# A change to a kernel

A Trainium2 kernel in Tile for eight cores. Each change is traced through the code before it is run; then its result is given, and at the end why.

## The inputs

From the reference program:

~~~python
D_MODEL = 1024
BATCH = 1
SEQ = 512
DEPTH = 2
D_ATTN = 512
ATTN_HEADS = 4
ATTN_QK_DIM = 64
ATTN_V_DIM = 128
Q_BLOCK = 128
REL_BUCKETS = 32
REL_MAX_DISTANCE = 128
SUBLN_EPS = 1e-5
D_HYENA = 512
HYENA_ORDER = 2
HYENA_SHORT_CONV = 3
N_DIRS = 2
FILTER_BANDS = 16
FILTER_EMB = 2 * FILTER_BANDS + 1
FILTER_WIDTH = 64
FAST_DECAY_PCT = 0.3
SLOW_DECAY_PCT = 1.5
DECAY_TARGET = 1e-2
NORM_EPS = 1e-6
FILTER_CH = N_DIRS * HYENA_ORDER * D_HYENA
W_IN_COLS = 4 * D_ATTN + 4 * D_HYENA + 2 * D_MODEL
kernel_name = "hybrid_diffattn_hyena_encoder"
_drawn_inputs = setup_float32
def setup_float32(seed: int = 0) -> dict:
    key = jax.random.key(0)
    ks = jax.random.split(key, 26)
    def nrm(k, shape, s):
        return jax.random.normal(k, shape, jnp.float32) * s
    deltas0 = jnp.linspace(math.log(FAST_DECAY_PCT) / DECAY_TARGET,
                           math.log(SLOW_DECAY_PCT) / DECAY_TARGET, FILTER_CH, dtype=jnp.float32)
    return {
        "x": nrm(ks[0], (BATCH, SEQ, D_MODEL), 1.0),
        "rel_bias": nrm(ks[1], (REL_BUCKETS, ATTN_HEADS), 0.1),
        "pre_norm": 1.0 + nrm(ks[2], (DEPTH, D_MODEL), 0.02),
        "post_norm": 1.0 + nrm(ks[3], (DEPTH, D_MODEL), 0.02),
        "w_in": nrm(ks[4], (DEPTH, D_MODEL, W_IN_COLS), D_MODEL ** -0.5),
        "lam_q1": nrm(ks[5], (DEPTH, ATTN_QK_DIM), 0.1),
        "lam_k1": nrm(ks[6], (DEPTH, ATTN_QK_DIM), 0.1),
        "lam_q2": nrm(ks[7], (DEPTH, ATTN_QK_DIM), 0.1),
        "lam_k2": nrm(ks[8], (DEPTH, ATTN_QK_DIM), 0.1),
        "subln": 1.0 + nrm(ks[9], (DEPTH, ATTN_V_DIM), 0.02),
        "conv_w": nrm(ks[10], (DEPTH, HYENA_SHORT_CONV, 3 * D_HYENA), HYENA_SHORT_CONV ** -0.5),
        "conv_b": nrm(ks[11], (DEPTH, 3 * D_HYENA), 0.02),
        "flt_w1": nrm(ks[12], (DEPTH, FILTER_EMB, FILTER_WIDTH), FILTER_EMB ** -0.5),
        "flt_b1": nrm(ks[13], (DEPTH, FILTER_WIDTH), 0.1),
        "flt_w2": nrm(ks[14], (DEPTH, FILTER_WIDTH, FILTER_WIDTH), FILTER_WIDTH ** -0.5),
        "flt_b2": nrm(ks[15], (DEPTH, FILTER_WIDTH), 0.1),
        "flt_w3": nrm(ks[16], (DEPTH, FILTER_WIDTH, FILTER_WIDTH), FILTER_WIDTH ** -0.5),
        "flt_b3": nrm(ks[17], (DEPTH, FILTER_WIDTH), 0.1),
        "flt_freq": 1.0 + nrm(ks[18], (DEPTH, FILTER_WIDTH), 0.01),
        "flt_w_out": nrm(ks[19], (DEPTH, FILTER_WIDTH, FILTER_CH), 0.1 * FILTER_WIDTH ** -0.5),
        "flt_deltas": deltas0[None, :] + nrm(ks[20], (DEPTH, FILTER_CH), 0.01),
        "flt_bias": nrm(ks[21], (DEPTH, HYENA_ORDER, D_HYENA), 0.1),
        "w_pa": nrm(ks[22], (DEPTH, D_ATTN, D_MODEL), D_ATTN ** -0.5),
        "w_ph": nrm(ks[23], (DEPTH, D_HYENA, D_MODEL), D_HYENA ** -0.5),
        "w_out": nrm(ks[24], (DEPTH, D_MODEL, D_MODEL), D_MODEL ** -0.5),
    }
def setup_float32(seed=0):
    import zlib
    import numpy as np
    out = dict(_drawn_inputs(seed))
    spreads = {}
    factors = {'conv_b': 6.763, 'flt_b1': 3.741, 'flt_b2': 2.896, 'flt_b3': 2.667, 'flt_freq': 8.0}
    for name, (base, spread) in spreads.items():
        noise = np.random.default_rng([zlib.crc32(name.encode()), seed]).standard_normal(out[name].shape)
        drawn = base * np.exp(spread * noise) if base else spread * noise
        out[name] = __import__('jax').numpy.asarray(drawn.astype(out[name].dtype))
    for name, factor in factors.items():
        out[name] = (out[name] * factor).astype(out[name].dtype)
    return out
def setup_inputs():
    return {k: jnp.asarray(v).astype(jnp.bfloat16) for k, v in setup_float32(0).items()}
~~~

## The kernel

This version passes the check below. Lines that stand in the diff are not repeated here, as marked.

~~~python
import contextlib
import math
import numpy as np
import ml_dtypes
import concourse.bass as bass
from concourse import mybir, masks
AF = mybir.ActivationFunctionType
ALU = mybir.AluOpType
BF = mybir.dt.bfloat16
F32 = mybir.dt.float32
GROUPS = [list(range(8))]
S, D, L = 512, 1024, 2
NORM_EPS, SUBLN_EPS = 1e-6, 1e-5
def input_shard_spec():
    return {"x": (None, ("core_a", "core_b", "hbm"), None)}
def _bucket(rel):
    n = abs(rel)
    if n < 8:
        b = n
    else:
        b = 8 + sum(n >= t for t in (12, 16, 23, 32, 46, 64, 91))
    return b + (16 if rel > 0 else 0)
def _tables():
    bf = ml_dtypes.bfloat16
    i = np.arange(512, dtype=np.float64)
    th1 = np.pi * np.outer(i, 2 * i + 1) / 1024.0
    th2 = np.pi * np.outer(2 * i + 1, 2 * i + 1) / 2048.0
    cs1 = np.stack([np.cos(th1), np.sin(th1)]) / 512.0
    cs2 = np.stack([np.cos(th2), np.sin(th2)])
    def lay(a):
        return np.ascontiguousarray(a.reshape(2, 4, 128, 512).transpose(2, 0, 1, 3).reshape(128, 4096)).astype(bf)
    t = np.linspace(0.0, 1.0, S, dtype=np.float32)
    f = np.linspace(1e-4, 15, 16, dtype=np.float32)
    ang = (np.float32(2.0 * math.pi) * np.arange(S, dtype=np.float32)[:, None] * f[None, :] / np.float32(S)).astype(np.float32)
    z = np.concatenate([t[:, None], np.cos(ang), -np.sin(ang)], axis=1).astype(np.float32)
    zt = np.ascontiguousarray(z.reshape(8, 64, 33).transpose(0, 2, 1))
    cst = np.zeros((8, 128, 6), np.float32)
    cst[:, :, 0:4] = -t.reshape(4, 128).T
    for r in range(8):
        cst[r, :, 4 + r % 2] = 1.0
    oh = np.zeros((32, 1024), np.float32)
    for j in range(1023):
        oh[_bucket(j - 511), j] = 1.0
    return lay(cs1), lay(cs2), zt, cst, oh.astype(bf), np.concatenate([np.eye(128), np.eye(128)[:, ::-1]], axis=1).astype(bf)
def kernel(tc, ins, outs):
    with contextlib.ExitStack() as es:
        _body(tc, ins, outs, es)
def _body(tc, ins, outs, es):
    nc = tc.nc
    cs1_np, cs2_np, zt_np, cst_np, oh_np, id_np = _tables()
    cs1_d = nc.inline_tensor(cs1_np, name="cs1_tab")
    cs2_d = nc.inline_tensor(cs2_np, name="cs2_tab")
    zt_d = nc.inline_tensor(zt_np, name="zt_tab")
    cst_d = nc.inline_tensor(cst_np, name="cst_tab")
    oh_d = nc.inline_tensor(oh_np, name="oh_tab")
    id_d = nc.inline_tensor(id_np, name="id_tab")
    g_d = nc.dram_tensor("g_scratch", [1024], BF)
    x_in, w_in, out = ins["x"], ins["w_in"], outs[0]
    E = mybir.EngineType
    C = es.enter_context(tc.sbuf_pool(name="const", bufs=1))
    W = es.enter_context(tc.sbuf_pool(name="work", bufs=1))
    P = es.enter_context(tc.psum_pool(name="ps", bufs=1))
    V, A, T, G = nc.vector, nc.scalar, nc.tensor, nc.gpsimd
    def ct(shape, dt, name, tag=None):
        return C.tile(shape, dt, name=name, tag=tag or name)
    def wt(shape, dt, name, bufs=None):
        return W.tile(shape, dt, name=name, tag={"og": "thz", "m2": "c2"}.get(name, name), bufs=bufs)
    def pt(tag, shape=(128, 512), dt=F32):
        return P.tile(list(shape), dt, name="ps_" + tag, tag=tag, bufs={"mm": 3, "att": 2, "hy": 2, "sm": 1}[tag])
    def bc(ap, axis, n):
        a = ap.unsqueeze(axis)
        shp = list(a.shape)
        shp[axis] = n
        return a.broadcast_to(shp)
    def after(dma, ins_):
        tc.add_manual_dep(dma.ins, ins_.ins.name, mybir.DependencyInfo(mybir.DependencyClass.Sync, mybir.DependencyReason.DATA), reason="order of the loads")
    pid = nc.sync.partition_id()
    es.enter_context(tc.manual_schedule(engines={E.PE, E.Activation, E.DVE, E.SP}))
    x_rows = ct([64, D], BF, "x_rows")
    nc.sync.dma_start(out=x_rows[:], in_=x_in[0])
# ... lines 81 to 95 stand in the diff
            return nc.sync.dma_start(out=t[:], in_=v[:, :, bass.ds(c0, n)])
        tv = t[:].rearrange("p k (j c) -> p k j c", j=nsec)
        c00, off = c0
        v = v[:, :, c00:c00 + 512 * nsec].rearrange("p k (j c) -> p k j c", j=nsec)
        for j in range(nsec):
# ... lines 101 to 112 stand in the diff
            go(lambda: wsec(d[what], l, (c00, pid * 64), 64, 2))
        elif what == "v":
            d["v"] = ct([128, 8, 128], BF, f"w_v{l}")
            go(lambda: wsec(d["v"], l, (pid // 2) * 128 + 1024, 128, 1))
        elif what == "za":
            d["za"] = ct([128, 8, 512], BF, f"w_za{l}")
            v = w_in[l].rearrange("(k p) c -> p k c", p=128)
            for i in range(4):
                go(lambda: nc.sync.dma_start(out=d["za"][:, 2 * i:2 * i + 2], in_=v[:, 2 * i:2 * i + 2, 1536:2048]))
        elif what in ("ga", "gh"):
            d[what] = ct([128, 8, 128], BF, f"w_{what}{l}", tag=f"w_{what}")
            go(lambda: wsec(d[what], l, pid * 128 + (4096 if what == "ga" else 5120), 128, 1))
        elif what in ("pa", "ph", "wo"):
            n = 8 if what == "wo" else 4
            src = ins[{"pa": "w_pa", "ph": "w_ph", "wo": "w_out"}[what]][l].rearrange("(k p) c -> p k c", p=128)
            d[what] = ct([128, n, D], BF, f"w_{what}{l}", tag=f"w_{what}" if what in ("wo", "ph") else None)
            for k in range(n):
                go(lambda: nc.sync.dma_start(out=d[what][:, k], in_=src[:, k]))
    load_w(0, "hA")
    rowsB = ct([64, 192], BF, "rowsB")
    G.memset(rowsB[:], 0.0)
    fw2 = ct([128, 64], BF, "fw2")
    nc.sync.dma_start(out=fw2[:], in_=ins["flt_w2"].rearrange("l k w -> (l k) w"))
    fw3 = ct([128, 64], BF, "fw3")
    nc.sync.dma_start(out=fw3[:], in_=ins["flt_w3"].rearrange("l k w -> (l k) w"))
    cwv = ins["conv_w"].rearrange("l t (j c) -> (l t) j c", j=3)
# ... lines 139 to 150 stand in the diff
    cbv2 = ins["conv_b"].rearrange("(o l) (j c) -> o l j c", j=3, o=1)
    for l in range(L):
        nc.sync.dma_start(out=cbr[:, l], in_=cbv2[:, l, 0:2, bass.ds(pid * 64, 64)])
# ... lines 154 to 168 stand in the diff
    V.memset(ones_n[:], 1.0 / 1024.0)
    eps_n = ct([128, 1], F32, "eps_n")
    V.memset(eps_n[:], NORM_EPS)
    ones_s = ct([128, 128], BF, "ones_s")
# ... lines 173 to 178 stand in the diff
    V.memset(eps_n16[:], 16.0 * NORM_EPS)
    eps_s = ct([128, 1], F32, "eps_s")
    V.memset(eps_s[:], SUBLN_EPS)
    ub = []
    for l in range(L):
        u = ct([128, 514], BF, f"ub{l}")
        V.memset(u[:, 0:1], 0.0)
        V.memset(u[:, 513:514], 0.0)
        ub.append(u)
    fbd = []
    for j in range(2):
        b = ct([128, 128], F32, f"fbd{j}")
        V.memset(b[:], 0.0)
        fbd.append(b)
    def dummy(n, ps=None):
        ps = ps or pt("mm")
        for _ in range(n):
            T.matmul(ps[:], lhsT=warm[:, 0:128], rhs=warm[:], start=True, stop=True)
    dummy(4)
    xT = ct([128, 8, 64], F32, "xT")
    px = pt("mm", (128, 8, 64), BF)
    for k in range(8):
        T.transpose(px[:, k, :], x_rows[:, k * 128:(k + 1) * 128], ident[0:64, 0:64])
# ... lines 202 to 211 stand in the diff
        return colsB[:, 8 + 8 * l:16 + 8 * l]
    def norm_sum(lhsT, rhss, n):
        ps = pt("sm", (128, n))
        k = len(rhss)
        for i, rhs in enumerate(rhss):
            T.matmul(ps[:], lhsT=lhsT, rhs=rhs, start=(i == 0), stop=(i == k - 1))
        return ps
    def rstd(ps, n, eps, name):
        ln = wt([128, n], F32, name + "_ln")
        A.activation(ln[:], ps[:], AF.Ln, bias=eps[:])
        r = wt([128, n], F32, name + "_r")
        A.activation(r[:], ln[:], AF.Exp, scale=-0.5)
        return r
    def xgain(l):
        xg = wt([128, 8, 64], F32, "xg")
        V.tensor_tensor(xg[:], xT[:], bc(pre_g(l), 2, 64), op=ALU.mult)
        return xg
    hps = [[ct([128, 2, 8, 64], BF, f"hT{l}_{i}", tag=f"hT{i}") for i in range(4)] for l in range(L)]
    hown = [ct([128, 8, 64], BF, f"hown{l}") for l in range(L)]
    def send_h(l, xg, r):
        h, hp = hown[l], hps[l]
        for i in range(4):
            hi = V.tensor_tensor(h[:, 2 * i:2 * i + 2], xg[:, 2 * i:2 * i + 2], bc(r[:], 1, 2), op=ALU.mult)
        with tc.collective(replica_groups=GROUPS, shared_outs=[t[:] for t in hp], sems=4, stream=f"h{l}") as cc:
            incs = []
            for i in range(4):
                incs.append(cc.remote_dma_broadcast_einops(
                    hp[i][:], h[:, 2 * i:2 * i + 2],
                    remote_sem=cc.sems[i], repeat="R p k t -> S p k R t"))
            for i in range(4):
                cc.wait_inc(cc.sems[i], incs[i], acquire=[hp[i][:]])
        return hi
    def a2a(dst, src, stream):
        with tc.collective(replica_groups=GROUPS, shared_outs=[dst[:]], sems=1, stream=stream) as cc:
# ... lines 246 to 267 stand in the diff
    MAGIC = 12582912.0
    a_prev = zt
    for j in range(3):
        ps = pt("sm", (128, 64))
        lhs = f1 if j == 0 else fbd[j - 1]
        T.matmul(ps[:], lhsT=lhs[:], rhs=a_prev[:], start=True, stop=True)
        u = wt([128, 64], F32, "mlp_u", 2)
        V.tensor_scalar(u[:], ps[:], fs[:, 0:1], fb[:, j:j + 1], op0=ALU.mult, op1=ALU.add)
        k = wt([128, 64], F32, "mlp_k")
        V.tensor_scalar(k[:], u[:], MAGIC, MAGIC, op0=ALU.add, op1=ALU.subtract)
        fr = wt([128, 64], F32, "mlp_f")
        V.tensor_tensor(fr[:], u[:], k[:], op=ALU.subtract)
        a = wt([128, 64], BF if j == 2 else F32, f"mlp_a{j}")
        last_sin = A.activation(a[:], fr[:], AF.Sin, scale=6.283185)
        a_prev = a
        dummy(3)
    a3 = ct([128, 8, 64], BF, "a3")
    with tc.collective(replica_groups=GROUPS, shared_outs=[a3[:]], sems=1, stream="a3") as cc:
        inc = cc.remote_dma_broadcast_einops(a3[:], a_prev[:], remote_sem=cc.sems[0], repeat="R p f -> S p R f")
        cc.wait_inc(cc.sems[0], inc, acquire=[a3[:]])
    A.preload_act_table_set("exp_and_others")
    for i in range(2):
        after(nc.sync.dma_start(out=cs1[:, i].rearrange("p b c -> p (b c)"), in_=cs1_d[:, 2048 * i:2048 * i + 2048]), last_sin)
    load_w(0, "hB")
    pr = pt("sm", (128, 64), BF)
    T.transpose(pr[:], rowsB[:, 0:128], ident[0:64, 0:64])
    colsB = ct([128, 64], F32, "colsB")
    V.tensor_copy(colsB[:], pr[:])
    pr2 = pt("sm", (64, 64), BF)
    T.transpose(pr2[:], rowsB[:, 128:192], ident[0:64, 0:64])
# ... lines 298 to 338 stand in the diff
        for ft in range(4):
            for lt in range(4):
                T.matmul(ps[:, ft], lhsT=cs1[:, ri, lt, ft * 128:(ft + 1) * 128], rhs=ab[:, ri, lt],
                         start=(lt == 0), stop=(lt == 3 and ri == 1))
            if ri == 0:
                T.matmul(ps[:, ft], lhsT=ones_b[:], rhs=fbi[:, 2 * l:2 * l + 2].rearrange("p a c -> p (a c)"),
                         start=False, stop=True)
        if ri == 0:
            A.copy(ha[:], ps[:])
        else:
            A.copy(hb[:, :, 1], ps[:])
            A.mul(hb[:, :, 0], ps[:], -1.0)
    def proj(l, nm):
        hp, w = hps[l], wl[l][nm]
        ps = pt("mm")
        for k in range(8):
# ... lines 355 to 366 stand in the diff
        Y = wt([128, 4, 2, n, 64], BF, f"Y{n}")
# ... lines 368 to 377 stand in the diff
            b = t2[:, s].rearrange("p f r c -> p (f r) c")
            V.tensor_tensor(Y[:, s].rearrange("p f r n c -> p (f r) n c"), bc(a, 2, n), bc(b, 2, n), op=ALU.add)
        return Y
    lam_init = [0.8 - 0.6 * math.exp(-0.3 * l) for l in range(L)]
# ... lines 382 to 399 stand in the diff
        p, _ = proj(l, "hA")
# ... lines 401 to 407 stand in the diff
        kT = wt([64, 512], BF, "kT")
        V.tensor_copy(kT[:], p[64:128])
        pc = pt("hy", (128, 4, 128))
        for i in range(4):
            for tap in range(3):
                T.matmul(pc[:, i], lhsT=ub[l][:, i * 128 + tap:i * 128 + tap + 128], rhs=dw[:, cw + tap],
                         start=(tap == 0), stop=False)
            T.matmul(pc[:, i], lhsT=ones_r[:], rhs=cbr[:, l].rearrange("p a c -> p (a c)"), start=False, stop=True)
        hvx = wt([128, 4, 128], BF, "hvx")
        V.tensor_copy(hvx[:], pc[:])
        wT = wt([128, 4, 512], BF, "wT")
        es_, ads = {}, {}
        def logits(qt):
            pl = pt("att")
            T.matmul(pl[:], lhsT=qT[:, qt * 128:(qt + 1) * 128], rhs=kT[:], start=True, stop=True)
            lg = wt([128, 512], F32, "lg", 2)
            mx = wt([128, 1], F32, "mx", 2)
            V.tensor_tensor_reduce(lg[:], pl[:], hank[:, qt], 1.0, -1e30, ALU.add, ALU.max, accum_out=mx[:])
            nm = wt([128, 1], F32, "nm", 2)
            V.tensor_scalar(nm[:], mx[:], -1.0, None, op0=ALU.mult)
            e = wt([128, 512], BF, "e", 4)
            sm = wt([128, 1], F32, "smx", 2)
            A.activation(e[:], lg[:], AF.Exp, bias=nm[:], accum_out=sm[:])
            es_[qt] = (e, sm)
        def soft_scale(qt):
            e, sm = es_[qt]
            rs = wt([128, 1], F32, "rs", 2)
            V.reciprocal(rs[:], sm[:])
            ad = wt([128, 128], BF, "ad", 2)
            V.tensor_scalar(ad[:], anti, rs[:, 0:1], None, op0=ALU.mult)
            ads[qt] = ad
        def pw_mm(qt):
            e, ad = es_[qt][0], ads[qt]
            pw = pt("att", (128, 4, 128))
            for k in range(4):
                T.matmul(pw[:, k], lhsT=e[:, k * 128:(k + 1) * 128], rhs=ad[:], start=True, stop=True)
            A.copy(wT[:, :, (3 - qt) * 128:(4 - qt) * 128], pw[:])
        if l == 0:
            filt_time(0, "mm")
        logits(0)
        logits(1)
        pv = pt("mm", (128, 4, 128))
        for i in range(4):
# ... lines 451 to 463 stand in the diff
        c2 = wt([128, 512], F32, "c2")
        c2 = c2[0:64]
        A.activation(c2[:], p[0:64], AF.Identity, scale=cols2[:, cw + 1:cw + 2], bias=cols2[:, 6 + l:7 + l])
        phB = p
        z = pt("hy", (128, 4, 64))
        for tt in range(4):
            for ft in range(4):
# ... lines 471 to 489 stand in the diff
            T.matmul(po[:], lhsT=v[:, k], rhs=wT[:, k], start=(k == 0), stop=(k == 3))
        oT = wt([128, 512], BF, "oT")
        A.copy(oT[:], po[:])
        oR = wt([128, 8, 64], BF, "oR")
# ... lines 494 to 511 stand in the diff
                T.matmul(py[:], lhsT=Y[:, ft, ri].rearrange("p n c -> p (n c)"), rhs=cs2[:, ri, ft, :], start=(ft == 0 and ri == 0), stop=(ft == 3 and ri == 1))
        yh = wt([128, 512], BF, "yh")
# ... lines 514 to 524 stand in the diff
        V.scalar_tensor_tensor(oc[:], ov[:, :, 1], nlam[:, l:l + 1], ov[:, :, 0], op0=ALU.mult, op1=ALU.add)
# ... lines 526 to 544 stand in the diff
        m = wt([128, 8, 64], BF, "m")
        ph = [pt("mm", (128, 4, 64)) for _ in range(2)]
        for hf in range(2):
            for c in range(4):
                for h in range(4):
                    T.matmul(ph[hf][:, c], lhsT=w["ph"][:, h, (4 * hf + c) * 128:(4 * hf + c + 1) * 128], rhs=yS[:, h], start=(h == 0), stop=(h == 3))
# ... lines 551 to 571 stand in the diff
        for h in range(4):
            for k in range(8):
                T.matmul(pz[:, h], lhsT=wl[l]["za"][:, k, h * 128:(h + 1) * 128], rhs=hown[l][:, k], start=(k == 0), stop=(k == 7))
        pzf = pz[:].rearrange("p h t -> p (h t)")
        th = wt([128, 256], F32, "thza")
# ... lines 577 to 612 stand in the diff
    for i in range(2):
        nc.sync.dma_start(out=out[0].rearrange("(r p) c -> p r c", p=64)[:, :, 512 * i:512 * i + 512], in_=xall[i][:])
~~~

## The check

Each version is built for the chip and then run in the instruction-level simulator with its race detector on. The run must end, and the outputs must be finite and agree with the reference within bounds. A version can fail by a data race, a semaphore race, a deadlock, NaN or inf, wrong values, a read of memory that it has not written, or a refusal by the build. The simulator fills memory that was never written with NaN and refuses most reads of bytes that still belong to an earlier tile. Tile gives a tile its slot at its first write; tiles of one tag take their slots in the order in which the code first writes them, while other ready work may be reordered; a deadlock over slots is found when the kernel is built.

## Change 1, to the kernel above

~~~diff
--- before.py
+++ after.py
@@ -81,15 +81,16 @@
     idt = ct([128, 256], BF, "idt")
     A.dma_start(out=idt[:], in_=id_d[:, :])
     ident, anti = idt[:, 0:128], idt[:, 128:256]
-    rowsA = ct([32, 128], BF, "rowsA")
-    A.dma_start(out=rowsA[0:16, 0:128], in_=ins["pre_norm"].rearrange("l (k p) -> (l k) p", p=128))
+    rowsP = ct([16, 128], BF, "rowsP")
+    rowsA = ct([4, 128], BF, "rowsA")
+    A.dma_start(out=rowsP[:], in_=ins["pre_norm"].rearrange("l (k p) -> (l k) p", p=128))
     A.preload_act_table_set("natural_log_exp_and_others")
     zt = ct([33, 64], F32, "zt")
     nc.sync.dma_start(out=zt[:], in_=zt_d[bass.ds(pid, 1)].rearrange("o k t -> (o k) t"))
     fw1 = ct([33, 128], BF, "fw1")
     nc.sync.dma_start(out=fw1[:].rearrange("k (l w) -> k l w", l=2), in_=ins["flt_w1"].rearrange("l k w -> k l w"))
     for j, nm in enumerate(("flt_b1", "flt_b2", "flt_b3", "flt_freq")):
-        G.dma_start(out=rowsA[16 + j:17 + j, 0:128], in_=ins[nm].rearrange("(o l) w -> o (l w)", o=1))
+        G.dma_start(out=rowsA[j:j + 1, 0:128], in_=ins[nm].rearrange("(o l) w -> o (l w)", o=1))
     def wsec(t, l, c0, n, nsec):
         v = w_in[l].rearrange("(k p) c -> p k c", p=128)
         if nsec == 1:
@@ -101,12 +102,16 @@
             r = nc.sync.dma_start(out=tv[:, :, j], in_=v[:, :, j, bass.ds(off, n)])
         return r
     wl = [dict() for _ in range(L)]
-    def load_w(l, what, dep=None):
+    flight = []
+    def load_w(l, what, dep=None, depth=None):
         d = wl[l]
-        def go(*args):
-            r = args[0]()
+        def go(issue):
+            r = issue()
             if dep is not None:
                 after(r, dep)
+            if depth and len(flight) >= depth:
+                after(r, flight[-depth])
+            flight.append(r)
         if what in ("hA", "hB", "qk"):
             d[what] = ct([128, 8, 128], BF, f"w_{what}{l}")
             c00 = {"hA": 2048, "hB": 3072, "qk": 0}[what]
@@ -139,12 +144,12 @@
     cbv = ins["conv_b"].rearrange("l (j c) -> l j c", j=3)
     cs1 = ct([128, 2, 4, 512], BF, "cs1")
     cs2 = ct([128, 2, 4, 512], BF, "cs2")
-    for i in range(2):
-        nc.sync.dma_start(out=cs2[:, i].rearrange("p b c -> p (b c)"), in_=cs2_d[:, 2048 * i:2048 * i + 2048])
     nc.sync.dma_start(out=rowsB[0:6, :].rearrange("r (j c) -> r j c", j=3), in_=cwv[:, :, bass.ds(pid * 64, 64)])
     nc.sync.dma_start(out=rowsB[6:8, :].rearrange("r (j c) -> r j c", j=3), in_=cbv[:, :, bass.ds(pid * 64, 64)])
     cst = ct([128, 6], F32, "cst")
     nc.sync.dma_start(out=cst[:], in_=cst_d[bass.ds(pid, 1)].rearrange("o p c -> (o p) c"))
+    for i in range(2):
+        nc.sync.dma_start(out=cs2[:, i].rearrange("p b c -> p (b c)"), in_=cs2_d[:, 2048 * i:2048 * i + 2048])
     rb = ct([32, 1], BF, "rb")
     nc.sync.dma_start(out=rb[:], in_=ins["rel_bias"][:, bass.ds(pid // 2, 1)])
     cbr = ct([1, 2, 2, 64], BF, "cbr")
@@ -154,15 +159,16 @@
     fwo = ct([128, 4, 64], BF, "fwo")
     fwov = ins["flt_w_out"].rearrange("l k (j c) -> (l k) j c", j=4)
     nc.sync.dma_start(out=fwo[:], in_=fwov[:, :, bass.ds(pid * 64, 64)])
-    dl = ct([128, 8, 64], BF, "dl")
+    dl = ct([1, 8, 64], BF, "dl")
     dlv = ins["flt_deltas"].rearrange("(o l) (j c) -> o (l j) c", j=4, o=1)
+    nc.sync.dma_start(out=dl[:], in_=dlv[:, :, bass.ds(pid * 64, 64)])
     oh = ct([32, 1024], BF, "oh")
     G.dma_start(out=oh[:], in_=oh_d[:, :])
     G.dma_start(out=rowsB[8:24, 0:128], in_=ins["post_norm"].rearrange("l (k p) -> (l k) p", p=128))
     G.dma_start(out=rowsB[24:26, 0:128], in_=ins["subln"][:, :])
-    lamv = ct([128, 4, 128], BF, "lamv")
+    lamv = ct([1, 4, 128], BF, "lamv")
     for j, nm in enumerate(("lam_q1", "lam_k1", "lam_q2", "lam_k2")):
-        G.dma_start(out=lamv[:, j], in_=ins[nm].rearrange("(o l) w -> o (l w)", o=1).broadcast_to([128, 128]))
+        G.dma_start(out=lamv[:, j], in_=ins[nm].rearrange("(o l) w -> o (l w)", o=1))
     warm = ct([128, 512], BF, "warm")
     V.memset(warm[:], 0.0)
     ones_n = ct([128, 128], BF, "ones_n")
@@ -173,6 +179,8 @@
     V.memset(ones_s[:], 1.0 / 128.0)
     ones_r = ct([1, 128], BF, "ones_r")
     V.memset(ones_r[:], 1.0)
+    ones_f = ct([1, 128], F32, "ones_f")
+    V.memset(ones_f[:], 1.0)
     ones_b = ct([1, 128], BF, "ones_b")
     V.memset(ones_b[:], 1.0 / 512.0)
     eps_n16 = ct([128, 1], F32, "eps_n16")
@@ -202,10 +210,10 @@
     sq = wt([128, 8, 64], BF, "sqx")
     A.activation(sq[:], px[:], AF.Square)
     V.tensor_copy(xT[:], px[:])
-    pr = pt("sm", (128, 32), BF)
-    T.transpose(pr[:], rowsA[:, :], ident[0:32, 0:32])
-    cols = ct([128, 32], F32, "cols")
-    V.tensor_copy(cols[:, 0:20], pr[:, 0:20])
+    pr = pt("sm", (128, 16), BF)
+    T.transpose(pr[:], rowsP[:, :], ident[0:16, 0:16])
+    cols = ct([128, 16], F32, "cols")
+    V.tensor_copy(cols[:], pr[:])
     def pre_g(l):
         return cols[:, 8 * l:8 * l + 8]
     def post_g(l):
@@ -246,22 +254,32 @@
             inc = cc.remote_dma_broadcast_einops(dst[:], src[:], remote_sem=cc.sems[0], rearrange="R p (S c) -> S p R c")
             cc.wait_inc(cc.sems[0], inc, acquire=[dst[:]])
     xg = xgain(0)
-    dummy(2)
     ps = norm_sum(ones_n[:], [sq[:, k] for k in range(8)], 64)
     r = rstd(ps, 64, eps_n, "pre")
     hsent = send_h(0, xg, r)
+    gsb = ct([1, 1024], BF, "gsb")
+    for j in range(2):
+        ps = pt("att", (1, 512))
+        T.matmul(ps[:], lhsT=rb[:], rhs=oh[:, j * 512:(j + 1) * 512], start=True, stop=True)
+        V.tensor_copy(gsb[:, j * 512:(j + 1) * 512], ps[:])
     load_w(0, "qk", hsent)
-    nc.sync.dma_start(out=dl[:], in_=dlv[:, :, bass.ds(pid * 64, 64)].broadcast_to([128, 8, 64]))
+    nc.sync.dma_start(out=g_d[:].rearrange("(o c) -> o c", o=1), in_=gsb[:])
     fbi = ct([1, 4, 64], BF, "fbi")
     fbv = ins["flt_bias"].rearrange("(o l) j c -> o (l j) c", o=1)
     nc.sync.dma_start(out=fbi[:], in_=fbv[:, :, bass.ds(pid * 64, 64)])
     load_w(0, "v")
+    hank = ct([128, 4, 512], BF, "hank")
+    nc.sync.dma_start(out=hank[:], in_=bass.AP(g_d[:].tensor, 0, [[1, 128], [128, 4], [1, 512]]))
+    pr = pt("sm", (128, 4), BF)
+    T.transpose(pr[:], rowsA[:, :], ident[0:4, 0:4])
+    mcol = ct([128, 4], F32, "mcol")
+    V.tensor_copy(mcol[:], pr[:])
     f1 = ct([33, 128], F32, "f1")
     V.tensor_copy(f1[:], fw1[:])
     fs = ct([128, 1], F32, "fs")
-    V.tensor_scalar(fs[:], cols[:, 19:20], 1.0 / (2.0 * math.pi), None, op0=ALU.mult)
+    V.tensor_scalar(fs[:], mcol[:, 3:4], 1.0 / (2.0 * math.pi), None, op0=ALU.mult)
     fb = ct([128, 3], F32, "fb")
-    V.tensor_scalar(fb[:], cols[:, 16:19], fs[:, 0:1], None, op0=ALU.mult)
+    V.tensor_scalar(fb[:], mcol[:, 0:3], fs[:, 0:1], None, op0=ALU.mult)
     for j, fw in enumerate((fw2, fw3)):
         V.tensor_copy(fbd[j][0:64, 0:64], fw[0:64, :])
         V.tensor_copy(fbd[j][64:128, 64:128], fw[64:128, :])
@@ -298,41 +316,34 @@
     cols2 = ct([64, 8], F32, "cols2")
     V.tensor_copy(cols2[:], pr2[:, 0:8])
     dw = ct([128, 6, 128], BF, "dw")
-    for r_ in range(3):
+    for r_ in range(6):
         V.tensor_scalar(dw[:, r_], ident, colsB[:, r_:r_ + 1], None, op0=ALU.mult)
-    gsb = ct([1, 1024], BF, "gsb")
-    for j in range(2):
-        ps = pt("att", (1, 512))
-        T.matmul(ps[:], lhsT=rb[:], rhs=oh[:, j * 512:(j + 1) * 512], start=True, stop=True)
-        A.copy(gsb[:, j * 512:(j + 1) * 512], ps[:])
-    G.dma_start(out=g_d[:].rearrange("(o c) -> o c", o=1), in_=gsb[:])
-    hank = ct([128, 4, 512], BF, "hank")
-    gap = g_d[:]
-    for qt in range(4):
-        G.dma_start(out=hank[:, qt], in_=bass.AP(gap.tensor, 128 * qt, [[1, 128], [1, 512]]))
     dabs = ct([128, 512], F32, "dabs")
-    dlf = dl[:].rearrange("p a c -> p (a c)")
-    V.scalar_tensor_tensor(dabs[:], dlf, -1.0, dlf, op0=ALU.mult, op1=ALU.max)
+    pd = pt("att")
+    T.matmul(pd[:], lhsT=ones_r[:], rhs=dl[:].rearrange("p a c -> p (a c)"), start=True, stop=True)
+    A.activation(dabs[:], pd[:], AF.Abs)
     decays = {}
     def mk_decay(l):
         decay = decays[l] = ct([128, 4, 256], F32, f"decay{l}", tag="decay")
         for lt in range(4):
             A.activation(decay[:, lt], dabs[:, 256 * l:256 * l + 256], AF.Exp, scale=cst[:, lt:lt + 1])
-        V.memset(decay[0:1, 0, 128:256], 0.0)
+        G.memset(decay[0:1, 0, 128:256], 0.0)
     mk_decay(0)
     abl = [ct([128, 2, 4, 128], BF, f"ab{l}") for l in range(L)]
     HA = [ct([128, 4, 128], BF, f"HA{l}") for l in range(L)]
     HB = [ct([128, 4, 2, 128], BF, f"HB{l}") for l in range(L)]
     def filt_time(l, tag):
         ab = abl[l]
-        for lt in range(4):
-            ps = pt(tag, (128, 256))
-            T.matmul(ps[:], lhsT=a3[64 * l:64 * l + 64, 2 * lt:2 * lt + 2, :].rearrange("p a b -> p (a b)"),
-                     rhs=fwo[64 * l:64 * l + 64].rearrange("p a c -> p (a c)"), start=True, stop=True)
-            hf = wt([128, 256], F32, "hf", 2)
-            V.tensor_tensor(hf[:], ps[:], decays[l][:, lt], op=ALU.mult)
-            G.tensor_tensor(ab[:, 0, lt], hf[:, 0:128], hf[:, 128:256], op=ALU.add)
-            G.tensor_tensor(ab[:, 1, lt], hf[:, 0:128], hf[:, 128:256], op=ALU.subtract)
+        for i in range(2):
+            ps = pt(tag, (128, 2, 256))
+            for j in range(2):
+                lt = 2 * i + j
+                T.matmul(ps[:, j], lhsT=a3[64 * l:64 * l + 64, 2 * lt:2 * lt + 2, :].rearrange("p a b -> p (a b)"),
+                         rhs=fwo[64 * l:64 * l + 64].rearrange("p a c -> p (a c)"), start=True, stop=True)
+            hf = wt([128, 2, 256], BF, "hf", 2)
+            V.tensor_tensor(hf[:], ps[:], decays[l][:, 2 * i:2 * i + 2], op=ALU.mult)
+            V.tensor_tensor(ab[:, 0, 2 * i:2 * i + 2], hf[:, :, 0:128], hf[:, :, 128:256], op=ALU.add)
+            G.tensor_tensor(ab[:, 1, 2 * i:2 * i + 2], hf[:, :, 0:128], hf[:, :, 128:256], op=ALU.subtract)
     def filt_freq(l, ri, tag):
         ab, ha, hb = abl[l], HA[l], HB[l]
         ps = pt(tag, (128, 4, 128))
@@ -355,12 +366,16 @@
             i = T.matmul(ps[:], lhsT=w[:, k], rhs=hp[k // 2][:, k % 2], start=(k == 0), stop=(k == 7))
         return ps, i
     def dft(u):
-        X = pt("hy", (128, 4, 2, 64))
-        for ft in range(4):
-            for ri in range(2):
-                for k in range(4):
-                    T.matmul(X[:, ft, ri], lhsT=cs2[:, ri, k, ft * 128:(ft + 1) * 128], rhs=u[:, k],
-                             start=(k == 0), stop=(k == 3))
+        X = []
+        for hf in range(2):
+            x_ = pt("hy", (128, 2, 2, 64))
+            for f in range(2):
+                ft = 2 * hf + f
+                for ri in range(2):
+                    for k in range(4):
+                        T.matmul(x_[:, f, ri], lhsT=cs2[:, ri, k, ft * 128:(ft + 1) * 128], rhs=u[:, k],
+                                 start=(k == 0), stop=(k == 3))
+            X.append(x_)
         return X
     def cmul(l, o, X, dup):
         n = 2 if dup else 1
@@ -368,10 +383,10 @@
         Xb = wt([128, 2, 2, 64], BF, "Xb")
         t1 = wt([128, 4, 2, 64], BF, "t1", 2)
         t2 = wt([128, 4, 2, 64], BF, "t2", 2)
-        A.copy(Xb[:], X[:, 2:4])
+        A.copy(Xb[:], X[1][:])
         for hf in range(2):
             s = slice(2 * hf, 2 * hf + 2)
-            src = X[:, s] if hf == 0 else Xb[:]
+            src = (X[0], Xb)[hf][:]
             V.tensor_tensor(t1[:, s], src, bc(HA[l][:, s, 64 * o:64 * o + 64], 2, 2), op=ALU.mult)
             V.tensor_tensor(t2[:, s], src[:, :, ::-1], HB[l][:, s, :, 64 * o:64 * o + 64], op=ALU.mult)
             a = t1[:, s].rearrange("p f r c -> p (f r) c")
@@ -382,18 +397,22 @@
     nlam = ct([128, 2], F32, "nlam")
     sgain = ct([128, 2], F32, "sgain")
     def lambdas():
-        lp = ct([128, 2, 2, 64], F32, "lp")
+        lp = ct([1, 2, 2, 64], F32, "lp")
         lv = lamv[:].rearrange("p (a b) (l w) -> p a b l w", b=2, l=2)
         for a in range(2):
             G.tensor_tensor(lp[:, a], lv[:, a, 0], lv[:, a, 1], op=ALU.mult)
-        ls = ct([128, 2, 2], F32, "ls")
+        ls = ct([1, 2, 2], F32, "ls")
         V.tensor_reduce(ls[:], lp[:], axis=mybir.AxisListType.X, op=ALU.add)
-        le = ct([128, 2, 2], F32, "le")
+        le = ct([1, 2, 2], F32, "le")
         A.activation(le[:], ls[:], AF.Exp)
-        V.tensor_tensor(nlam[:], le[:, 1], le[:, 0], op=ALU.subtract)
+        nl = ct([1, 2], F32, "nl")
+        V.tensor_tensor(nl[:], le[:, 1], le[:, 0], op=ALU.subtract)
         for l in range(L):
-            V.tensor_scalar(nlam[:, l:l + 1], nlam[:, l:l + 1], -lam_init[l], None, op0=ALU.add)
+            V.tensor_scalar(nl[:, l:l + 1], nl[:, l:l + 1], -lam_init[l], None, op0=ALU.add)
             V.tensor_scalar(sgain[:, l:l + 1], colsB[:, 24 + l:25 + l], 1.0 - lam_init[l], None, op0=ALU.mult)
+        ps = pt("sm", (128, 2))
+        T.matmul(ps[:], lhsT=ones_f[:], rhs=nl[:], start=True, stop=True)
+        V.tensor_copy(nlam[:], ps[:])
     def layer(l):
         w, hp = wl[l], hps[l]
         cw = 3 * l
@@ -401,7 +420,7 @@
         A.copy(ub[l][:, 1:513], p[:])
         p, iqk = proj(l, "qk")
         if l == 1:
-            for what in ("gh", "ph", "wo"):
+            for what in ("ga", "gh", "pa", "ph", "wo"):
                 load_w(1, what, iqk)
         qT = wt([64, 512], BF, "qT")
         A.mul(qT[:], p[0:64, ::-1], 0.125)
@@ -451,13 +470,15 @@
             for k in range(8):
                 T.matmul(pv[:, i], lhsT=hp[k // 2][:, k % 2, 2 * i:2 * i + 2, :].rearrange("p r t -> p (r t)"), rhs=w["v"][:, k],
                          start=(k == 0), stop=(k == 7))
-        v = wt([128, 4, 128], BF, "v")
-        A.copy(v[:], pv[:])
         if l == 0:
             filt_freq(0, 0, "mm")
             filt_freq(0, 1, "mm")
+        logits(2)
+        logits(3)
+        v = wt([128, 4, 128], BF, "v")
         X = dft(hvx[:, :, 0:64])
         Y = cmul(l, 0, X, False)
+        A.copy(v[:], pv[:])
         p, ihB = proj(l, "hB")
         thz = wt([128, 512], F32, "thz")
         A.activation(thz[64:128], p[64:128], AF.Tanh, scale=0.5)
@@ -471,19 +492,19 @@
                 for ri in range(2):
                     T.matmul(z[:, tt], lhsT=cs2[:, ri, ft, tt * 128:(tt + 1) * 128], rhs=Y[:, ft, ri, 0],
                              start=(ft == 0 and ri == 0), stop=(ft == 3 and ri == 1))
-        soft_scale(0)
+        for qt in range(4):
+            soft_scale(qt)
         z1 = wt([128, 4, 64], BF, "z1")
         V.tensor_tensor(z1[:], z[:], hvx[:, :, 64:128], op=ALU.mult)
-        soft_scale(1)
         pw_mm(0)
-        logits(2)
         pw_mm(1)
-        logits(3)
         X = dft(z1)
-        soft_scale(2)
+        V.scalar_tensor_tensor(c2[:, 1:512], phB[0:64, 0:511], cols2[:, cw:cw + 1], c2[:, 1:512], op0=ALU.mult, op1=ALU.add)
+        c2b = wt([64, 512], BF, "c2b")
+        V.scalar_tensor_tensor(c2b[:, 0:511], phB[0:64, 1:512], cols2[:, cw + 2:cw + 3], c2[:, 0:511], op0=ALU.mult, op1=ALU.add)
+        V.tensor_copy(c2b[:, 511:512], c2[:, 511:512])
+        pw_mm(2)
         Y = cmul(l, 1, X, True)
-        soft_scale(3)
-        pw_mm(2)
         pw_mm(3)
         po = pt("att")
         for k in range(4):
@@ -494,18 +515,11 @@
         a2a(oR, oT, f"o{l}")
         if l == 0:
             za_own(0)
-        p, _ = proj(l, "ga")
-        tga = wt([128, 512], BF, "tga")
-        A.activation(tga[:], p[:], AF.Tanh, scale=0.5)
-        gaR = wt([128, 8, 64], BF, "gaR")
-        a2a(gaR, tga, f"ga{l}")
-        V.scalar_tensor_tensor(c2[:, 1:512], phB[0:64, 0:511], cols2[:, cw:cw + 1], c2[:, 1:512], op0=ALU.mult, op1=ALU.add)
-        V.scalar_tensor_tensor(c2[:, 0:511], phB[0:64, 1:512], cols2[:, cw + 2:cw + 3], c2[:, 0:511], op0=ALU.mult, op1=ALU.add)
         s2 = wt([64, 512], BF, "s2")
         V.scalar_tensor_tensor(s2[:], thz[64:128], 1.0, phB[64:128], op0=ALU.add, op1=ALU.mult)
         gz = wt([128, 512], BF, "gz")
-        for hf in range(2):
-            V.scalar_tensor_tensor(gz[64 * hf:64 * hf + 64], s2[:], cst[0:64, 4 + hf:5 + hf], c2[:], op0=ALU.mult, op1=ALU.mult)
+        V.tensor_tensor(gz[0:64], s2[:], c2b[:], op=ALU.mult)
+        V.tensor_copy(gz[64:128], gz[0:64])
         py = pt("hy")
         for ft in range(4):
             for ri in range(2):
@@ -514,11 +528,9 @@
         V.tensor_tensor(yh[:], py[:], gz[:], op=ALU.mult)
         yhR = wt([128, 8, 64], BF, "yhR")
         a2a(yhR, yh, f"y{l}")
-        p, _ = proj(l, "gh")
-        tgh = wt([128, 512], BF, "tgh")
-        A.activation(tgh[:], p[:], AF.Tanh, scale=0.5)
-        ghR = wt([128, 8, 64], BF, "ghR")
-        a2a(ghR, tgh, f"gh{l}")
+        if l == 0:
+            mk_decay(1)
+            filt_time(1, "att")
         A.preload_act_table_set("natural_log_exp_and_others")
         ov = oR[:].rearrange("p (h c) t -> p h c t", c=2)
         oc = wt([128, 4, 64], F32, "oc")
@@ -526,19 +538,33 @@
         ocf = oc[:].rearrange("p h t -> p (h t)")
         sqo = wt([128, 256], BF, "sqo")
         A.activation(sqo[:], ocf, AF.Square)
+        p, _ = proj(l, "ga")
+        pga = p
         ps = norm_sum(ones_s[:], [sqo[:]], 256)
         r = rstd(ps, 256, eps_s, "sub")
+        A.preload_act_table_set("exp_and_others")
         og0 = wt([128, 256], F32, "og0")
         V.scalar_tensor_tensor(og0[:], ocf, sgain[:, l:l + 1], sza[l][:], op0=ALU.mult, op1=ALU.mult)
         ya = wt([128, 4, 64], BF, "ya")
         V.tensor_tensor(ya[:].rearrange("p h t -> p (h t)"), og0[:], r[:], op=ALU.mult)
+        tga = wt([128, 512], BF, "tga")
+        A.activation(tga[:], pga[:], AF.Tanh, scale=0.5)
+        gaR = wt([128, 8, 64], BF, "gaR")
+        a2a(gaR, tga, f"ga{l}")
+        p, _ = proj(l, "gh")
+        tgh = wt([128, 512], BF, "tgh")
+        A.activation(tgh[:], p[:], AF.Tanh, scale=0.5)
+        ghR = wt([128, 8, 64], BF, "ghR")
+        a2a(ghR, tgh, f"gh{l}")
+        A.preload_act_table_set("natural_log_exp_and_others")
         pa = pt("mm", (128, 8, 64))
         for c in range(8):
             for h in range(4):
                 T.matmul(pa[:, c], lhsT=w["pa"][:, h, c * 128:(c + 1) * 128], rhs=ya[:, h], start=(h == 0), stop=(h == 3))
         yv = yhR[:].rearrange("p (k c) t -> p k c t", c=2)
         yS = wt([128, 4, 64], BF, "yS")
-        V.tensor_tensor(yS[:], yv[:, :, 0], yv[:, :, 1], op=ALU.add)
+        V.tensor_copy(yS[0:64], yv[0:64, :, 0])
+        V.tensor_copy(yS[64:128], yv[64:128, :, 1])
         m1 = wt([128, 8, 64], F32, "m1")
         V.scalar_tensor_tensor(m1[:], gaR[:], 1.0, pa[:], op0=ALU.add, op1=ALU.mult)
         m2 = wt([128, 512], F32, "m2")[:].rearrange("p (k t) -> p k t", k=8)
@@ -551,21 +577,23 @@
             s = slice(4 * hf, 4 * hf + 4)
             V.scalar_tensor_tensor(m2[:, s], ghR[:, s], 1.0, ph[hf][:], op0=ALU.add, op1=ALU.mult)
             V.tensor_tensor(m[:, s], m1[:, s], m2[:, s], op=ALU.add)
-        po2 = pt("mm", (128, 8, 64))
+        po2 = [pt("mm", (128, 4, 64)) for _ in range(2)]
         for hf in range(2):
             for c in range(8):
                 for k in range(4 * hf, 4 * hf + 4):
-                    last = T.matmul(po2[:, c], lhsT=w["wo"][:, k, c * 128:(c + 1) * 128], rhs=m[:, k], start=(k == 0 and c == 0), stop=(k == 7),
-                                    skip_group_check=True)
+                    T.matmul(po2[c // 4][:, c % 4], lhsT=w["wo"][:, k, c * 128:(c + 1) * 128], rhs=m[:, k], start=(k == 0 and c % 4 == 0), stop=(k == 7),
+                             skip_group_check=True)
         sq2 = wt([128, 8, 64], BF, "sq2")
-        A.activation(sq2[:], po2[:], AF.Square)
         og = wt([128, 512], F32, "og")[:].rearrange("p (k t) -> p k t", k=8)
-        V.tensor_tensor(og[:], po2[:], bc(post_g(l), 2, 64), op=ALU.mult)
+        for hf in range(2):
+            s = slice(4 * hf, 4 * hf + 4)
+            A.activation(sq2[:, s], po2[hf][:], AF.Square)
+            V.tensor_tensor(og[:, s], po2[hf][:], bc(post_g(l)[:, s], 2, 64), op=ALU.mult)
+        if l == 0:
+            filt_freq(1, 0, "mm")
         ps = norm_sum(ones_n[:], [sq2[:, k] for k in range(8)], 64)
         r = rstd(ps, 64, eps_n16, "post")
-        V.tensor_tensor(og[:], og[:], bc(r[:], 1, 8), op=ALU.mult)
-        V.tensor_tensor(xT[:], xT[:], og[:], op=ALU.add)
-        return last
+        return og, r
     sza = [ct([128, 256], BF, f"sza{l}") for l in range(L)]
     def za_own(l):
         pz = pt("mm", (128, 4, 64))
@@ -577,36 +605,39 @@
         A.activation(th[:], pzf, AF.Tanh, scale=0.5)
         V.scalar_tensor_tensor(sza[l][:], th[:], 1.0, pzf, op0=ALU.add, op1=ALU.mult)
     for what in ("za", "ga", "gh", "pa", "ph", "wo"):
-        load_w(0, what)
-    for what in ("hA", "qk", "v", "za", "hB", "pa", "ga"):
-        load_w(1, what)
+        load_w(0, what, depth=3)
+    for what in ("hA", "qk", "v", "za", "hB"):
+        load_w(1, what, depth=2)
     lambdas()
-    layer(0)
+    og, r = layer(0)
     sq = wt([128, 8, 64], BF, "sqx")
-    A.activation(sq[:], xT[:], AF.Square)
+    for hf in range(2):
+        s = slice(4 * hf, 4 * hf + 4)
+        V.tensor_tensor(og[:, s], og[:, s], bc(r[:], 1, 4), op=ALU.mult)
+        V.tensor_tensor(xT[:, s], xT[:, s], og[:, s], op=ALU.add)
+        A.activation(sq[:, s], xT[:, s], AF.Square)
+    filt_freq(1, 1, "mm")
     xg = xgain(1)
-    for r_ in range(3, 6):
-        V.tensor_scalar(dw[:, r_], ident, colsB[:, r_:r_ + 1], None, op0=ALU.mult)
     ps = norm_sum(ones_n[:], [sq[:, k] for k in range(8)], 64)
     r = rstd(ps, 64, eps_n, "pre")
     send_h(1, xg, r)
     A.preload_act_table_set("exp_and_others")
-    mk_decay(1)
-    filt_time(1, "att")
+    dummy(4)
     za_own(1)
-    filt_freq(1, 0, "mm")
-    filt_freq(1, 1, "mm")
-    layer(1)
+    og, r = layer(1)
     xb = ct([128, 8, 64], BF, "xb")
-    V.tensor_copy(xb[:], xT[:])
-    pxo = pt("mm", (64, 8, 128), BF)
-    for k in range(8):
-        T.transpose(pxo[:, k], xb[:, k], ident)
-    xo = ct([64, 1024], BF, "xo")
-    V.tensor_copy(xo[:], pxo[:].rearrange("p a b -> p (a b)"))
+    xo = ct([64, 2, 512], BF, "xo")
+    for hf in range(2):
+        s = slice(4 * hf, 4 * hf + 4)
+        V.tensor_tensor(og[:, s], og[:, s], bc(r[:], 1, 4), op=ALU.mult)
+        V.tensor_tensor(xb[:, s], xT[:, s], og[:, s], op=ALU.add)
+        pxo = pt("mm", (64, 4, 128), BF)
+        for k in range(4):
+            T.transpose(pxo[:, k], xb[:, 4 * hf + k], ident)
+        A.copy(xo[:, hf], pxo[:].rearrange("p a b -> p (a b)"))
     xall = [ct([64, 8, 512], BF, f"xall{i}", tag=("cs1", "cs2")[i]) for i in range(2)]
     with tc.collective(replica_groups=GROUPS, shared_outs=[t[:] for t in xall], sems=2, stream="out") as cc:
-        incs = [cc.remote_dma_broadcast_einops(xall[i][:], xo[:, 512 * i:512 * i + 512], remote_sem=cc.sems[i], repeat="R p f -> S p R f")
+        incs = [cc.remote_dma_broadcast_einops(xall[i][:], xo[:, i], remote_sem=cc.sems[i], repeat="R p f -> S p R f")
                 for i in range(2)]
         for i in range(2):
             cc.wait_inc(cc.sems[i], incs[i], acquire=[xall[i][:]])
~~~

### Trace

**Step 1. Hunks in order.**
- Loads: `rowsP` [16,128] takes pre_norm; `rowsA` shrinks to [4,128]. `load_w` gains `depth` and the `flight` list. The cs2 loads move later; `dl` and `lamv` shrink to one partition.
- Setup: `ones_f` is new. `cols` is 16 wide and `mcol` [128,4] is new. `gsb`, the `g_d` store and the `hank` load move up, and the store and the load go to SP. `dw` gets all six taps at once. `dabs` comes from a matmul in an "att" bank.
- `filt_time`: two PSUM tiles [128,2,256] and a bf16 `hf`. The decay memset moves to GpSimd.
- `dft`/`cmul`: X becomes two "hy" tiles. `lambdas`: one partition, then a matmul broadcast through "sm".
- `layer`: `logits(2)` and `logits(3)` move before the first `dft`; `A.copy(v...)` moves behind `cmul`; all four `soft_scale` calls come together; the `c2` work moves up with `c2b`; ga/gh are reordered; `filt_time(1)` moves inside; `gz` is duplicated and `yS` selects halves; `po2` is split; `og, r` are returned.
- Tail: halves of `og`, `xT`, `xb` and `xo`.

**Step 2. Small loads.** Does `mcol` replace the old columns correctly? Rows j = 0..3 of `rowsA` are b1, b2, b3, freq; the transpose gives columns 0..3. `fs` reads `mcol[:, 3:4]` and `fb` reads `mcol[:, 0:3]`. This matches the old 16..18 and 19. `pre_g(1)` reads `cols[:, 8:16]`, inside 16. Settled.

**Step 3. hank.** Old loads used offset `128 * qt` with `[[1,128],[1,512]]`; the new one is `[[1,128],[128,4],[1,512]]` at 0. The largest index is 127 + 384 + 511 = 1022, inside 1024. The source is DRAM, so its later dimension is no partition step. Store and load are both on SP; the Trainium skill says that queue order does not order two DMAs, so the order rests on tracking of `g_d`, which both accesses name.

**Step 4. Throttled loads.** With depth 3, `flight[-3]` is always an earlier load, so the added edges point backwards. No cycle arises there.

**Step 5. One-partition operands.** `ones_r` [1,128] times `dl` [1,512] fills one bank, and `AF.Abs` reads it. `ones_f` and `nl` are both fp32, written by `V.memset` and by the subtract and add before the matmul. `sgain` reads `colsB`, written before `lambdas()` is called. Legal and written.

**Step 6. filt_time and dft banks.** [128,2,256] fp32 is 2 KiB, one bank; each j is a complete start/stop group in disjoint columns, so clearing bits between them loses nothing. Each `x_` holds 256 fp32 values, half a bank. "hy" has two slots: `pc` is read by `hvx` before `dft` in code order, so both X tiles can be placed, and `z` follows after `cmul` has read them.

**Step 7. Slots in the softmax.** Which tags now carry four live tiles? The printed `logits` is untouched: `lg`, `mx` and `nm` have 2 bufs, `e` has 4, and `sm = wt([128, 1], F32, "smx", 2)`. The readers are:
- `lg(q)` and `nm(q)`: last read by `A.activation(e[:], lg[:], AF.Exp, ...)` of the same q, so they free themselves inside `logits`.
- `e(q)`: read by `pw_mm(q)`; four slots hold four tiles.
- `sm(q)`: read by `V.reciprocal(rs[:], sm[:])` in `soft_scale(q)`.

Old order: logits 0, 1, then soft_scale 0, 1, then logits 2, 3. At most two `smx` tiles were live. New order: logits 0, 1, 2, 3, and only much later soft_scale 0..3.

By hand: `sm(0)` takes slot 0 and `sm(1)` slot 1. `sm(2)` is first written by the Exp of `logits(2)` through `accum_out=sm[:]`. Both slots are held, so that Exp needs `reciprocal(sm(0))` first.

**Step 8. Can that reciprocal run early?** `tc.manual_schedule(engines={E.PE, E.Activation, E.DVE, E.SP})` names both engines concerned, which puts them in code order. In layer 0 the printed order is:
- ACT: Exp(0), Exp(1), the `filt_freq` copies, Exp(2), Exp(3), then in `cmul` `A.copy(Xb[:], X[1][:])`, then `A.copy(v...)`, the thz Tanh and the c2 Identity.
- DVE: the reduces and `nm` of logits 2 and 3, then `cmul`'s multiplies, then reciprocal(0).

`cmul` reads `src = (X[0], Xb)[hf][:]`; at hf = 1 the DVE multiply into `t1` needs `Xb`. So:
- Exp(2) on ACT waits for the slot released by reciprocal(0) on DVE.
- reciprocal(0) stands behind the hf = 1 multiplies on DVE.
- Those multiplies wait for `A.copy(Xb...)` on ACT.
- That copy stands behind Exp(2) on ACT.

The cycle closes. Might DVE stop even earlier? `lg(3)` needs only Exp(1) and `nm(3)` only Exp(1), so DVE reaches `cmul` and stops there. PE does not help: nothing that it writes frees `smx`.

Could another slot exist? `wt` gives the tag its own name, since only "og" and "m2" are remapped, and passes `bufs=2`. No hunk touches that line. Had the four Exps shared one accumulator slot without a wait, the denominators would clash, but slots here wait for release.

**Step 9. The `ad` tag.** It has 2 bufs and four consecutive `soft_scale` calls. `ad(2)` waits for `pw_mm(0)` on PE, which follows the `z` matmuls and needs `ad(0)`, `e(0)` and an "att" slot. No DVE work after `soft_scale(2)` is required for it: "att" tiles 2 and 3 were already read by the reduces. `ad(3)` likewise waits for `pw_mm(1)`, which takes the second "att" slot. This tag alone would move.

**Step 10. Remaining places.** "mm": `pv` and the two `filt_freq` tiles fill three slots; `proj(l, "hB")` takes a slot freed by those copies or by `A.copy(v...)`, all earlier in code. `phB` is last read by the `s2` line, before `proj(l, "ga")`. `pa`, `ph[0]` and `ph[1]` make three, and `po2` follows their reads. `c2b` columns 0..510 and 511 are both written before `gz`. `gz[64:128]` copies `gz[0:64]`, and `yS` takes partitions 0..63 from even ranks and 64..127 from odd ranks; the duplicated `py` rows fill both halves, which replaces the masking by `cst`. `po2[c // 4]` starts once per bank at k = 0 and c % 4 == 0, so later columns overwrite on clear bits. `og` keeps the "thz" slot until its final reads, before layer 1 writes `thz`. None of these competes with the finding.

**Step 11. Weighing.** The `smx` cycle does not depend on timing: four statistics are kept alive in two slots, while ACT and DVE keep code order. It appears in layer 0 and should be met when slots are assigned at the build. The other places show no fault in the printed lines. The residual doubt is whether the builder might let the reciprocal move ahead despite the manual schedule. The forecast is a deadlock over the `smx` slots.

Verdict before the run: it deadlocks (chance of passing: 5 in 100).

### Result

The version deadlocked.

~~~text
concourse.bass_interp.DeadlockException: Deadlock detected!
Tile hT1_0_212 (needed by I-1156, InstRemoteDMABroadcastHostgenTriggerAnt from kernel.py::243) is waiting for a slot of tag 'hT0' of pool 'const' (bufs=1); all of that tag's slots are held by hT0_0_208.
Tile hT1_1_213 (needed by I-1156, InstRemoteDMABroadcastHostgenTriggerAnt from kernel.py::243) is waiting for a slot of tag 'hT1' of pool 'const' (bufs=1); all of that tag's slots are held by hT0_1_209.
Tile hT1_2_214 (needed by I-1156, InstRemoteDMABroadcastHostgenTriggerAnt from kernel.py::243) is waiting for a slot of tag 'hT2' of pool 'const' (bufs=1); all of that tag's slots are held by hT0_2_210.
Tile hT1_3_215 (needed by I-1156, InstRemoteDMABroadcastHostgenTriggerAnt from kernel.py::243) is waiting for a slot of tag 'hT3' of pool 'const' (bufs=1); all of that tag's slots are held by hT0_3_211.
Tile smx_587 (needed by I-588, InstActivation from kernel.py::449) is waiting for a slot of tag 'smx' (without tag= or offset=, a tile's tag is its name) of pool 'work' (bufs=2); all of that tag's slots are held by smx_493, smx_503.
If the tiles on a line above must be live at the same time, raise bufs= for their tag or give some of them another tag.
Core 0, ins I-598, InstActivation from kernel.py::449 deadlocked waiting for instruction I-588, InstActivation from kernel.py::449 to start in instruction I-598
Core 0, ins I-638, InstTensorCopy from kernel.py::386 deadlocked waiting for instruction I-598, InstActivation from kernel.py::449 to start in instruction I-638
Core 0, ins I-642, InstTensorTensor from kernel.py::390 deadlocked waiting for instruction I-638, InstTensorCopy from kernel.py::386 to complete in instruction I-642
Core 0, ins I-643, InstTensorTensor from kernel.py::391 deadlocked waiting for instruction I-638, InstTensorCopy from kernel.py::386 to complete in instruction I-643
[cut]
~~~

## Trying a fix

Steps 7 and 8 found this. Tile smx_587, written by I-588, is `sm(2)`; smx_493 and smx_503 are `sm(0)` and `sm(1)`. I-598, I-638, I-642 and I-643 are the stalled chain; the cut hides its end. Four denominators now live together, so `smx` needs four slots.

~~~diff
--- before.py
+++ after.py
@@ -446,5 +446,5 @@
             V.tensor_scalar(nm[:], mx[:], -1.0, None, op0=ALU.mult)
             e = wt([128, 512], BF, "e", 4)
-            sm = wt([128, 1], F32, "smx", 2)
+            sm = wt([128, 1], F32, "smx", 4)
             A.activation(e[:], lg[:], AF.Exp, bias=nm[:], accum_out=sm[:])
             es_[qt] = (e, sm)
~~~

Four `smx` slots hold all four denominators, so the Exps of `logits(2)` and `logits(3)` no longer wait for reciprocals behind `cmul`. The hT lines should clear as later waiters. `ad` keeps two slots: its third and fourth writes need only `pw_mm(0)` and `pw_mm(1)`, which PE can reach. Two more [128, 1] tiles cost little space. A hidden fault in left-out lines, in the race detector or in rounding remains the risk. Chance of passing: 82 in 100.

The patched version was refused by the build.

~~~text
ValueError: Not enough space for pool "work" with 57.9375 kb per partition, max_allocated=0 in MemoryType.SB. There was 57.90625 kb per partition left
Pool allocated at kernel.py:61
~~~

### A second try, on top of the first

The first try named the right fault but its patch fell short on space: the build refused pool "work" before any schedule was tested. The pool asks for 57.9375 kb with 57.90625 kb left, 0.03125 kb or 32 bytes too much. A [128, 1] fp32 tile is padded to 32 bytes, so two more `smx` slots added 64 bytes. A repair that keeps four `smx` slots must free at least 32 bytes elsewhere. `mx` and `rs` serve: each is written and last read on DVE, inside one `logits` or one `soft_scale`, before DVE writes the next tile of the tag. One slot each returns 64 bytes. `nm` is read by ACT and `ad` by PE, so their second slots do useful work and stay.

~~~diff
--- before.py
+++ after.py
@@ -441,5 +441,5 @@
             T.matmul(pl[:], lhsT=qT[:, qt * 128:(qt + 1) * 128], rhs=kT[:], start=True, stop=True)
             lg = wt([128, 512], F32, "lg", 2)
-            mx = wt([128, 1], F32, "mx", 2)
+            mx = wt([128, 1], F32, "mx", 1)
             V.tensor_tensor_reduce(lg[:], pl[:], hank[:, qt], 1.0, -1e30, ALU.add, ALU.max, accum_out=mx[:])
             nm = wt([128, 1], F32, "nm", 2)
@@ -451,5 +451,5 @@
         def soft_scale(qt):
             e, sm = es_[qt]
-            rs = wt([128, 1], F32, "rs", 2)
+            rs = wt([128, 1], F32, "rs", 1)
             V.reciprocal(rs[:], sm[:])
             ad = wt([128, 128], BF, "ad", 2)
~~~

The pool falls to 57.875 kb, its size before the first try, and 57.90625 kb are left. No new wait crosses engines: `mx(q)` ends at the `nm` line and `rs(q)` at the `ad` line, both ahead of the next write in DVE's order. The `smx` cycle should stay open. The whole schedule still has to be met for the first time, so a later deadlock, a race or a wrong value in left-out lines is the remaining risk. Chance of passing: 83 in 100.

The patched version passed the check.

The run confirms that four `smx` slots end the deadlock and that `work` fits with one slot each for `mx` and `rs`; the four slots alone were refused for space, the single slots were not tried alone, and the patched version was not run on a chip. It cures the fault and keeps the change's order. It gives up the spare `mx` and `rs` slots, so each next write on DVE waits for DVE's last read. The first try's two extra slots took 64 bytes where 32 were left. No other printed place needs mending.

## Why change 1 failed

A tile keeps its slot until its last use, here its last read, so a write that needs the slot must not stand ahead, through engines held in code order by `tc.manual_schedule`, of that same use. Before the change, `soft_scale(0)` and `soft_scale(1)` stood before `logits(2)` and `logits(3)`, so two sums were live at most. The first try met a second limit: every added slot takes its padded size from a pool that is nearly full.

On a chip. The build stops while the instructions are being ordered, so no program exists and nothing reaches a chip.

The trace in hindsight. The forecast was right. Steps 7 and 8 decided it. Step 8's "DVE reaches `cmul` and stops there" fits the printed waits, and the result settles Step 11's doubt about the reciprocal moving ahead: it did not.

Step 9 judged that "ad" with two slots would move by itself; the patched version keeps two slots and passed, which bears this out. The trace did not foresee the hT lines; they went once the `smx` cycle was open, with nothing about those tiles changed. It did not count the space left in `work`, which a repair by more slots needs. Step 3 leans on the tracking of `g_d`, whose working the printed lines do not show; the patched version keeps those lines and passed.

To carry over. When calls that write a rotating tile are moved ahead of the calls that read it, count the tiles live at once against `bufs`, the small accumulator outputs included, and follow each engine's code order from the write that must wait to the read that would free its slot. Before raising `bufs`, count the padded bytes against the space left, and look for slots whose tiles are written and last read on one engine, with each last read ahead of the next write of the tag.
